# Mixer projections: a split-precision fp32r path for the dq0 weight unit, with helpers that make high and low parts of weights and activations

A Trainium2 kernel in Tile, reviewed for correctness before it was run.

## The reference

~~~python
import math
import jax
import jax.numpy as jnp
from jax import lax
import numpy as np
D_MODEL = 1024
BATCH = 1
SEQ = 256
DEPTH = 2
HEAD_DIM = 64
GROUP_HEADS = 4
GROUP_WIDTH = GROUP_HEADS * HEAD_DIM
N_GROUPS = 4
D_MIX = N_GROUPS * GROUP_WIDTH
NSA_HEADS = GROUP_HEADS
GDN_HEADS = GROUP_HEADS
MLSTM_HEADS = GROUP_HEADS
CMP_STRIDE = 16
CMP_BLOCK = 2 * CMP_STRIDE
CMP_HIDDEN = 256
SLC_BLOCK = 64
N_SLC = 16
N_LOCAL_SLC = 2
WINDOW = 512
Q_BLOCK = 128
FORCE = 1e6
N_BUCKETS = 32
MAX_DISTANCE = 128
SC_WIDTH = 3
GDN_CONV = 4
GDN_CHUNK = 64
MLSTM_CHUNK = 64
D_FF = 2816
N_SUBLAYERS = 3
EPS = 1e-6
IN_LAYOUT = (
    ("a_q", GROUP_WIDTH), ("a_k_cmp", HEAD_DIM), ("a_v_cmp", HEAD_DIM),
    ("a_k_slc", HEAD_DIM), ("a_v_slc", HEAD_DIM), ("a_k_win", HEAD_DIM), ("a_v_win", HEAD_DIM),
    ("a_gate", 3 * NSA_HEADS),
    ("b_b", GROUP_WIDTH), ("b_c", GROUP_WIDTH), ("b_x", GROUP_WIDTH),
    ("c_q", GROUP_WIDTH), ("c_k", GROUP_WIDTH), ("c_v", GROUP_WIDTH),
    ("c_beta", GDN_HEADS), ("c_alpha", GDN_HEADS), ("c_z", GROUP_WIDTH),
    ("d_q", GROUP_WIDTH), ("d_k", GROUP_WIDTH), ("d_v", GROUP_WIDTH),
    ("d_i", MLSTM_HEADS), ("d_f", MLSTM_HEADS), ("d_o", GROUP_WIDTH),
)
D_IN = sum(s for _, s in IN_LAYOUT)
kernel_name = "hymba_style_nsa_conv_gdn_mlstm_macaron"
def rms_norm(x, g):
    xf = x.astype(jnp.float32)
    y = xf * lax.rsqrt(jnp.mean(xf * xf, axis=-1, keepdims=True) + EPS)
    return (y * g).astype(x.dtype)
def l2_norm(x):
    xf = x.astype(jnp.float32)
    return (xf * lax.rsqrt(jnp.sum(xf * xf, axis=-1, keepdims=True) + EPS)).astype(x.dtype)
def adaln_pre(h, g, shift, scale):
    return rms_norm(h, g) * (1 + scale) + shift
def swiglu(h, w13, w2):
    a, b = jnp.split(h @ w13, 2, axis=-1)
    return (jax.nn.silu(a) * b) @ w2
def causal_dwconv(x, w):
    K, C = w.shape
    return lax.conv_general_dilated(
        x, w[:, None, :], window_strides=(1,), padding=[(K - 1, 0)],
        dimension_numbers=("NWC", "WIO", "NWC"), feature_group_count=C)
def masked_softmax(logits, mask):
    l = jnp.where(mask, logits.astype(jnp.float32), -1e30)
    m = jnp.max(l, axis=-1, keepdims=True)
    e = jnp.where(mask, jnp.exp(l - m), 0.0)
    return e / jnp.maximum(jnp.sum(e, axis=-1, keepdims=True), 1e-30)
def t5_bucket(dist):
    n = jnp.maximum(dist, 0)
    max_exact = N_BUCKETS // 2
    nf = jnp.maximum(n, 1).astype(jnp.float32)
    large = max_exact + (jnp.log(nf / max_exact) / math.log(MAX_DISTANCE / max_exact)
                         * (N_BUCKETS - max_exact)).astype(jnp.int32)
    large = jnp.minimum(large, N_BUCKETS - 1)
    return jnp.where(n < max_exact, n, large)
def nsa_mixer(q, k_cmp, v_cmp, k_slc, v_slc, k_win, v_win, gate_raw, q_norm_g, k_norm_g,
              cmp_pos, cmp_k_w1, cmp_k_w2, cmp_v_w1, cmp_v_w2, t5_table):
    B, T = q.shape[0], q.shape[1]
    dt = q.dtype
    H, dh = NSA_HEADS, HEAD_DIM
    scale = dh ** -0.5
    q = rms_norm(q.reshape(B, T, H, dh), q_norm_g) * scale
    k_slc = rms_norm(k_slc, k_norm_g)
    k_win = rms_norm(k_win, k_norm_g)
    t = jnp.arange(T)
    nc = T // CMP_STRIDE - 1
    def compress(kv, w1, w2):
        ch = kv.reshape(B, T // CMP_STRIDE, CMP_STRIDE, dh)
        blocks = jnp.concatenate([ch[:, :-1], ch[:, 1:]], axis=2) + cmp_pos
        hid = jax.nn.silu(blocks.reshape(B, nc, CMP_BLOCK * dh) @ w1)
        return hid @ w2
    kc = rms_norm(compress(k_cmp, cmp_k_w1, cmp_k_w2), k_norm_g)
    vc = compress(v_cmp, cmp_v_w1, cmp_v_w2)
    cmp_end = jnp.arange(nc) * CMP_STRIDE + CMP_BLOCK - 1
    cmp_dist = t[:, None] - cmp_end[None, :]
    cmp_bias = t5_table[t5_bucket(cmp_dist)].transpose(2, 0, 1)
    cmp_logits = jnp.einsum("bthd,bnd->bhtn", q, kc) + cmp_bias
    p_cmp = masked_softmax(cmp_logits, cmp_dist >= 0)
    o_cmp = jnp.einsum("bhtn,bnd->bthd", p_cmp.astype(dt), vc)
    nblk = T // SLC_BLOCK
    n_sel = min(N_SLC, nblk)
    ci = np.arange(nc)[:, None]
    bj = np.arange(nblk)[None, :]
    overlap = ((ci * CMP_STRIDE < (bj + 1) * SLC_BLOCK)
               & (ci * CMP_STRIDE + CMP_BLOCK > bj * SLC_BLOCK)).astype(np.float32)
    score = jnp.sum(p_cmp, axis=1) @ jnp.asarray(overlap)
    cur = (t // SLC_BLOCK)[:, None]
    blk = jnp.arange(nblk)[None, :]
    forced = (blk == 0) | ((cur - blk >= 0) & (cur - blk < N_LOCAL_SLC))
    score = jnp.where(forced, FORCE, score)
    score = jnp.where(blk <= cur, score, -FORCE)
    _, sel_idx = lax.top_k(score, n_sel)
    ks_blocks = k_slc.reshape(B, nblk, SLC_BLOCK, dh)
    vs_blocks = v_slc.reshape(B, nblk, SLC_BLOCK, dh)
    kw_p = jnp.pad(k_win, ((0, 0), (WINDOW, 0), (0, 0)))
    vw_p = jnp.pad(v_win, ((0, 0), (WINDOW, 0), (0, 0)))
    nq = T // Q_BLOCK
    J = n_sel * SLC_BLOCK
    def qblock(i):
        s = i * Q_BLOCK
        qb = lax.dynamic_slice_in_dim(q, s, Q_BLOCK, axis=1)
        tq = s + jnp.arange(Q_BLOCK)
        kwb = lax.dynamic_slice_in_dim(kw_p, s, WINDOW + Q_BLOCK, axis=1)
        vwb = lax.dynamic_slice_in_dim(vw_p, s, WINDOW + Q_BLOCK, axis=1)
        kpos = s - WINDOW + jnp.arange(WINDOW + Q_BLOCK)
        wd = tq[:, None] - kpos[None, :]
        wmask = (wd >= 0) & (wd < WINDOW) & (kpos[None, :] >= 0)
        wl = jnp.einsum("bqhd,bkd->bhqk", qb, kwb) + t5_table[t5_bucket(wd)].transpose(2, 0, 1)
        o_w = jnp.einsum("bhqk,bkd->bqhd", masked_softmax(wl, wmask).astype(dt), vwb)
        idx = lax.dynamic_slice_in_dim(sel_idx, s, Q_BLOCK, axis=1)
        ksel = jax.vmap(lambda kb, ib: kb[ib])(ks_blocks, idx)
        vsel = jax.vmap(lambda vb, ib: vb[ib])(vs_blocks, idx)
        spos = idx[..., None] * SLC_BLOCK + jnp.arange(SLC_BLOCK)
        sd = (tq[None, :, None, None] - spos).reshape(B, Q_BLOCK, J)
        sl = jnp.einsum("bqhd,bqnsd->bhqns", qb, ksel).reshape(B, H, Q_BLOCK, J)
        sl = sl + t5_table[t5_bucket(sd)].transpose(0, 3, 1, 2)
        ps = masked_softmax(sl, (sd >= 0)[:, None]).astype(dt)
        o_s = jnp.einsum("bhqj,bqjd->bqhd", ps, vsel.reshape(B, Q_BLOCK, J, dh))
        return o_w, o_s
    o_win, o_slc = lax.map(qblock, jnp.arange(nq))
    o_win = o_win.transpose(1, 0, 2, 3, 4).reshape(B, T, H, dh)
    o_slc = o_slc.transpose(1, 0, 2, 3, 4).reshape(B, T, H, dh)
    g = jax.nn.sigmoid(gate_raw.reshape(B, T, H, 3))
    o = g[..., 0:1] * o_cmp + g[..., 1:2] * o_slc + g[..., 2:3] * o_win
    return o.reshape(B, T, GROUP_WIDTH)
def short_conv_mixer(b_gate, c_gate, xs, conv_w):
    return b_gate * causal_dwconv(c_gate * xs, conv_w)
def to_chunks(a, L):
    B, T, H = a.shape[:3]
    a = a.reshape((B, T // L, L, H) + a.shape[3:])
    return a.transpose((1, 0, 3, 2) + tuple(range(4, a.ndim)))
def from_chunks(a):
    N, B, H, L, d = a.shape
    return a.transpose(1, 0, 3, 2, 4).reshape(B, N * L, H, d)
def chunk_gated_delta_rule(q, k, v, g, beta):
    f32 = jnp.float32
    L = GDN_CHUNK
    q, k, v = (to_chunks(a.astype(f32), L) for a in (q, k, v))
    g = to_chunks(g.astype(f32), L)
    beta = to_chunks(beta.astype(f32), L)
    gc = jnp.cumsum(g, axis=-1)
    incl = jnp.tril(jnp.ones((L, L), bool))
    strict = jnp.tril(jnp.ones((L, L), bool), -1)
    seg = jnp.exp(jnp.where(incl, gc[..., :, None] - gc[..., None, :], -jnp.inf))
    kb = k * beta[..., None]
    a_mat = jnp.where(strict, jnp.einsum("nbhid,nbhjd->nbhij", kb, k) * seg, 0.0) + jnp.eye(L, dtype=f32)
    rhs = jnp.concatenate([v * beta[..., None], kb * jnp.exp(gc)[..., None]], axis=-1)
    sol = lax.linalg.triangular_solve(a_mat, rhs, left_side=True, lower=True, unit_diagonal=True)
    u, w = sol[..., :HEAD_DIM], sol[..., HEAD_DIM:]
    qk = jnp.einsum("nbhid,nbhjd->nbhij", q, k) * seg
    q_dec = q * jnp.exp(gc)[..., None]
    k_dec = k * jnp.exp(gc[..., -1:] - gc)[..., None]
    g_tot = jnp.exp(gc[..., -1])
    def step(S, inp):
        u_c, w_c, qd_c, kd_c, qk_c, gt_c = inp
        v_new = u_c - jnp.einsum("bhlk,bhkv->bhlv", w_c, S)
        o = jnp.einsum("bhlk,bhkv->bhlv", qd_c, S) + jnp.einsum("bhij,bhjv->bhiv", qk_c, v_new)
        S = S * gt_c[..., None, None] + jnp.einsum("bhlk,bhlv->bhkv", kd_c, v_new)
        return S, o
    S0 = jnp.zeros(u.shape[1:3] + (HEAD_DIM, HEAD_DIM), f32)
    _, o = lax.scan(step, S0, (u, w, q_dec, k_dec, qk, g_tot))
    return from_chunks(o)
def gated_deltanet(q, k, v, beta_raw, alpha_raw, z, conv_w, A_log, dt_bias, norm_g):
    B, T = q.shape[0], q.shape[1]
    qkv = jax.nn.silu(causal_dwconv(jnp.concatenate([q, k, v], axis=-1), conv_w))
    q, k, v = (a.reshape(B, T, GDN_HEADS, HEAD_DIM) for a in jnp.split(qkv, 3, axis=-1))
    q = l2_norm(q) * HEAD_DIM ** -0.5
    k = l2_norm(k)
    beta = jax.nn.sigmoid(beta_raw)
    g = -jnp.exp(A_log) * jax.nn.softplus(alpha_raw + dt_bias)
    o = chunk_gated_delta_rule(q, k, v, g, beta).astype(z.dtype)
    o = rms_norm(o, norm_g) * jax.nn.silu(z.reshape(B, T, GDN_HEADS, HEAD_DIM))
    return o.reshape(B, T, GROUP_WIDTH)
def mlstm_chunkwise(q, k, v, i_pre, f_pre):
    f32 = jnp.float32
    L = MLSTM_CHUNK
    q, k, v = (to_chunks(a.astype(f32), L) for a in (q, k, v))
    log_i = to_chunks(i_pre.astype(f32), L)
    log_f = to_chunks(jax.nn.log_sigmoid(f_pre.astype(f32)), L)
    b = jnp.cumsum(log_f, axis=-1)
    incl = jnp.tril(jnp.ones((L, L), bool))
    log_w = jnp.where(incl, b[..., :, None] - b[..., None, :] + log_i[..., None, :], -jnp.inf)
    m_intra = jnp.max(log_w, axis=-1)
    log_w_end = b[..., -1:] - b + log_i
    m_end = jnp.max(log_w_end, axis=-1)
    qk = jnp.einsum("nbhid,nbhjd->nbhij", q, k)
    def step(carry, inp):
        C, n, m = carry
        q_c, k_c, v_c, b_c, lw_c, mi_c, lwe_c, me_c, qk_c = inp
        log_inter = b_c + m[..., None]
        m_t = jnp.maximum(log_inter, mi_c)
        w_inter = jnp.exp(log_inter - m_t)
        s = qk_c * jnp.exp(lw_c - m_t[..., None])
        num = (w_inter[..., None] * jnp.einsum("bhlk,bhkv->bhlv", q_c, C)
               + jnp.einsum("bhij,bhjv->bhiv", s, v_c))
        den = w_inter * jnp.einsum("bhlk,bhk->bhl", q_c, n) + jnp.sum(s, axis=-1)
        h = num / jnp.maximum(jnp.abs(den), jnp.exp(-m_t))[..., None]
        m_new = jnp.maximum(b_c[..., -1] + m, me_c)
        w_old = jnp.exp(b_c[..., -1] + m - m_new)
        w_new = jnp.exp(lwe_c - m_new[..., None])
        C = w_old[..., None, None] * C + jnp.einsum("bhl,bhlk,bhlv->bhkv", w_new, k_c, v_c)
        n = w_old[..., None] * n + jnp.einsum("bhl,bhlk->bhk", w_new, k_c)
        return (C, n, m_new), h
    Bsz, H = q.shape[1], q.shape[2]
    carry0 = (jnp.zeros((Bsz, H, HEAD_DIM, HEAD_DIM), f32), jnp.zeros((Bsz, H, HEAD_DIM), f32),
              jnp.zeros((Bsz, H), f32))
    _, h = lax.scan(step, carry0, (q, k, v, b, log_w, m_intra, log_w_end, m_end, qk))
    return from_chunks(h)
def mlstm_mixer(q, k, v, i_raw, f_raw, o_raw, f_bias, norm_g):
    B, T = q.shape[0], q.shape[1]
    heads = lambda a: a.reshape(B, T, MLSTM_HEADS, HEAD_DIM)
    h = mlstm_chunkwise(heads(q), heads(k) * HEAD_DIM ** -0.5, heads(v), i_raw, f_raw + f_bias)
    h = rms_norm(h.astype(q.dtype), norm_g) * jax.nn.sigmoid(heads(o_raw))
    return h.reshape(B, T, GROUP_WIDTH)
def setup_inputs(seed: int = 0) -> dict:
    key = jax.random.key(seed)
    ks = jax.random.split(key, 32)
    L, D, F = DEPTH, D_MODEL, D_FF
    nrm = lambda k, shape, s: jax.random.normal(k, shape, jnp.float32) * s
    dt = jnp.exp(jax.random.uniform(ks[22], (L, GDN_HEADS), jnp.float32, math.log(1e-3), math.log(1e-1)))
    return {
        "x": nrm(ks[0], (BATCH, SEQ, D), 1.0),
        "c": nrm(ks[1], (BATCH, D), 1.0),
        "ada_w": nrm(ks[2], (L, D, 3 * N_SUBLAYERS * D), 0.5 * D ** -0.5),
        "ada_b": nrm(ks[3], (L, 3 * N_SUBLAYERS * D), 0.02),
        "norm_g": 1.0 + nrm(ks[4], (L, N_SUBLAYERS, D), 0.02),
        "ffn1_w13": nrm(ks[5], (L, D, 2 * F), D ** -0.5),
        "ffn1_w2": nrm(ks[6], (L, F, D), F ** -0.5),
        "ffn2_w13": nrm(ks[7], (L, D, 2 * F), D ** -0.5),
        "ffn2_w2": nrm(ks[8], (L, F, D), F ** -0.5),
        "w_in": nrm(ks[9], (L, D, D_IN), D ** -0.5),
        "b_in": nrm(ks[10], (L, D_IN), 0.02),
        "q_norm_g": 1.0 + nrm(ks[11], (L, HEAD_DIM), 0.02),
        "k_norm_g": 1.0 + nrm(ks[12], (L, HEAD_DIM), 0.02),
        "cmp_pos": nrm(ks[13], (L, CMP_BLOCK, HEAD_DIM), 0.1),
        "cmp_k_w1": nrm(ks[14], (L, CMP_BLOCK * HEAD_DIM, CMP_HIDDEN), (CMP_BLOCK * HEAD_DIM) ** -0.5),
        "cmp_k_w2": nrm(ks[15], (L, CMP_HIDDEN, HEAD_DIM), CMP_HIDDEN ** -0.5),
        "cmp_v_w1": nrm(ks[16], (L, CMP_BLOCK * HEAD_DIM, CMP_HIDDEN), (CMP_BLOCK * HEAD_DIM) ** -0.5),
        "cmp_v_w2": nrm(ks[17], (L, CMP_HIDDEN, HEAD_DIM), CMP_HIDDEN ** -0.5),
        "t5_table": nrm(ks[18], (N_BUCKETS, NSA_HEADS), 0.5),
        "sc_conv_w": nrm(ks[19], (L, SC_WIDTH, GROUP_WIDTH), SC_WIDTH ** -0.5),
        "gdn_conv_w": nrm(ks[20], (L, GDN_CONV, 3 * GROUP_WIDTH), GDN_CONV ** -0.5),
        "gdn_A_log": jnp.log(jax.random.uniform(ks[21], (L, GDN_HEADS), jnp.float32, 1.0, 16.0)),
        "gdn_dt_bias": dt + jnp.log(-jnp.expm1(-dt)),
        "gdn_norm_g": 1.0 + nrm(ks[23], (L, HEAD_DIM), 0.02),
        "mlstm_f_bias": 3.0 + jax.random.uniform(ks[24], (L, MLSTM_HEADS), jnp.float32, 0.0, 3.0),
        "mlstm_norm_g": 1.0 + nrm(ks[25], (L, HEAD_DIM), 0.02),
        "mix_norm_g": 1.0 + nrm(ks[26], (L, 2, GROUP_WIDTH), 0.02),
        "w_out": nrm(ks[27], (L, D_MIX, D), D_MIX ** -0.5),
    }
def reference(x, c, ada_w, ada_b, norm_g, ffn1_w13, ffn1_w2, ffn2_w13, ffn2_w2, w_in, b_in,
              q_norm_g, k_norm_g, cmp_pos, cmp_k_w1, cmp_k_w2, cmp_v_w1, cmp_v_w2, t5_table,
              sc_conv_w, gdn_conv_w, gdn_A_log, gdn_dt_bias, gdn_norm_g, mlstm_f_bias,
              mlstm_norm_g, mix_norm_g, w_out):
    B, T, D = x.shape
    names = [n for n, _ in IN_LAYOUT]
    splits = np.cumsum([s for _, s in IN_LAYOUT])[:-1].tolist()
    cond = jax.nn.silu(c)
    for l in range(DEPTH):
        mod = (cond @ ada_w[l] + ada_b[l]).reshape(B, N_SUBLAYERS, 3, 1, D)
        h = adaln_pre(x, norm_g[l, 0], mod[:, 0, 0], mod[:, 0, 1])
        x = x + 0.5 * mod[:, 0, 2] * swiglu(h, ffn1_w13[l], ffn1_w2[l])
        h = adaln_pre(x, norm_g[l, 1], mod[:, 1, 0], mod[:, 1, 1])
        p = dict(zip(names, jnp.split(h @ w_in[l] + b_in[l], splits, axis=-1)))
        y_a = nsa_mixer(p["a_q"], p["a_k_cmp"], p["a_v_cmp"], p["a_k_slc"], p["a_v_slc"],
                        p["a_k_win"], p["a_v_win"], p["a_gate"], q_norm_g[l], k_norm_g[l],
                        cmp_pos[l], cmp_k_w1[l], cmp_k_w2[l], cmp_v_w1[l], cmp_v_w2[l], t5_table)
        y_b = short_conv_mixer(p["b_b"], p["b_c"], p["b_x"], sc_conv_w[l])
        y_c = gated_deltanet(p["c_q"], p["c_k"], p["c_v"], p["c_beta"], p["c_alpha"], p["c_z"],
                             gdn_conv_w[l], gdn_A_log[l], gdn_dt_bias[l], gdn_norm_g[l])
        y_d = mlstm_mixer(p["d_q"], p["d_k"], p["d_v"], p["d_i"], p["d_f"], p["d_o"],
                          mlstm_f_bias[l], mlstm_norm_g[l])
        y = jnp.concatenate([rms_norm(y_a, mix_norm_g[l, 0]), rms_norm(y_b, mix_norm_g[l, 1]), y_c, y_d],
                            axis=-1)
        x = x + mod[:, 1, 2] * (y @ w_out[l])
        h = adaln_pre(x, norm_g[l, 2], mod[:, 2, 0], mod[:, 2, 1])
        x = x + 0.5 * mod[:, 2, 2] * swiglu(h, ffn2_w13[l], ffn2_w2[l])
    return x
_drawn_inputs = setup_inputs
def setup_inputs(seed=0):
    import zlib
    import numpy as np
    out = dict(_drawn_inputs(seed))
    spreads = {}
    factors = {'norm_g': 4.25,
     'b_in': 3.872,
     'q_norm_g': 8.0,
     'k_norm_g': 8.0,
     'cmp_pos': 3.688,
     'gdn_A_log': 4.054,
     'gdn_norm_g': 8.0,
     'mlstm_norm_g': 46.956,
     'mix_norm_g': 29.128}
    for name, (base, spread) in spreads.items():
        noise = np.random.default_rng([zlib.crc32(name.encode()), seed]).standard_normal(out[name].shape)
        drawn = base * np.exp(spread * noise) if base else spread * noise
        out[name] = jnp.asarray(drawn.astype(out[name].dtype))
    for name, factor in factors.items():
        out[name] = (out[name] * factor).astype(out[name].dtype)
    return out
~~~

## The kernel before

This version passed the check below.

Parts that the change does not touch are left out, as marked.

~~~python
import math
from contextlib import ExitStack
import numpy as np
import concourse.bass as bass
import concourse.tile as tile
from concourse import mybir
from concourse._compat import with_exitstack
F32 = mybir.dt.float32
F32R = mybir.dt.float32r
AF = mybir.ActivationFunctionType
ALU = mybir.AluOpType
I32 = mybir.dt.int32
AX = mybir.AxisListType
PSUM = bass.MemoryType.PSUM
DRAM = bass.MemoryType.DRAM
D = 1024
T = 256
L = 2
FF = 2816
NF = FF // 128
KD = D // 128
EPS = 1e-6
NEG = -float(2 ** 100)
ATANH = (0.3333334, 0.19999347, 0.14310312, 0.10697134, 0.12204702)
LAYOUT = (
# ... lines 26 to 30 left out
COLS = {}
# ... lines 32 to 37 left out
FEAT = [("k0", _half("c_k", 0)), ("k1", _half("c_k", 1)), ("q0", _half("c_q", 0)), ("q1", _half("c_q", 1)),
        ("v0", _half("c_v", 0)), ("v1", _half("c_v", 1)), ("z0", _half("c_z", 0)), ("z1", _half("c_z", 1)),
        ("dq0", _half("d_q", 0)), ("dq1", _half("d_q", 1)), ("dk0", _half("d_k", 0)), ("dk1", _half("d_k", 1)),
        ("o0", _half("d_o", 0)), ("o1", _half("d_o", 1)), ("aq0", _half("a_q", 0)), ("aq1", _half("a_q", 1)),
        ("ksw", np.concatenate([COLS["a_k_slc"], COLS["a_k_win"]])),
# ... lines 43 to 45 left out
FIDX = {n: i for i, (n, _) in enumerate(FEAT)}
FCOL = dict(FEAT)
TOKA = np.concatenate([COLS["c_alpha"], COLS["d_f"], COLS["c_beta"],
                       COLS["a_gate"].reshape(4, 3).T.reshape(-1), COLS["d_i"], COLS["a_v_slc"], COLS["a_v_win"]])
NTA = len(TOKA)
PL = {}
# ... lines 52 to 57 left out
NPL = _o
NP0 = PL["gconv"][0]
ADA_ORDER = []
# ... lines 61 to 64 left out
CO = {}
# ... lines 66 to 71 left out
NCO = _o
def _constants():
# ... lines 74 to 87 left out
    put("fold", np.tile(np.eye(32)[:, :16], (4, 1)))
# ... lines 89 to 100 left out
def _layout(i):
    f = {k: np.asarray(v) for k, v in i.items()}
    a = {}
    def chunks(w):
        return w.reshape(w.shape[0] // 128, 128, -1)
    a["xT"] = np.ascontiguousarray(f["x"][0].T.reshape(KD, 128, T).transpose(1, 0, 2))
    a["cb"] = np.ascontiguousarray(np.broadcast_to(f["c"].reshape(1, D), (128, D)))
    aw = f["ada_w"].transpose(0, 2, 1).reshape(L, 3, 3, 8, 128, D)
# ... lines 109 to 111 left out
    for n in ("ffn1", "ffn2"):
        w = np.empty((L, NF, 3, 128, 8, 128), np.float32)
        for l in range(L):
            for h in range(2):
                w[l, :, h] = f[n + "_w13"][l][:, h * FF:(h + 1) * FF].reshape(KD, 128, NF, 128).transpose(2, 1, 0, 3)
            w[l, :, 2] = f[n + "_w2"][l].reshape(NF, 128, 8, 128)
        a[n] = w.reshape(L, NF, 3, 128, 1024)
    wi = f["w_in"].reshape(L, KD, 128, -1).transpose(0, 2, 1, 3)
    a["winf"] = np.stack([wi[:, :, :, c].reshape(L, 128, 1024) for _, c in FEAT], 1)
    td = np.concatenate([wi[..., TOKA], wi[..., COLS["d_v"]]], -1)
# ... lines 122 to 156 left out
def trunk(ctx: ExitStack, tc: tile.TileContext, a: dict, out: bass.AP, dbg=None):
# ... lines 158 to 175 left out
    const = ctx.enter_context(tc.tile_pool(name="const", bufs=1))
    wk = ctx.enter_context(tc.tile_pool(name="wk", bufs=1))
    pp = ctx.enter_context(tc.tile_pool(name="pp", bufs=1, space=PSUM))
    dp = ctx.enter_context(tc.tile_pool(name="dp", bufs=1, space=DRAM))
    BUFS = {"tc": 8, "tp": 8, "td": 4, "ta": 5, "tk": 2, "ty": 4, "smc": 12, "sma5": 1, "smd": 12, "sma": 10, "raw": 4,
            "wh": 3, "wl": 3, "bg": 3, "bx": 3, "gp": 2, "th": 5}
    PBUFS = {"ab": 2, "c": 3, "y": 3}
    def mm(o, lhsT, rhs, start=True, stop=True):
        return pe.matmul(o, lhsT, rhs, start=start, stop=stop, skip_group_check=True)
    tr = pe.transpose
    def P(name, tag):
        return pp.tile([128, 512], F32, tag=tag, bufs=PBUFS[tag], name=name)
    def TT(name, tag, dtype=F32):
        return wk.tile([128, 512], dtype, tag=tag, bufs=BUFS[tag], name=name)
    def SM(shape, name, tag, dtype=F32):
        return wk.tile(shape, dtype, tag=tag, bufs=BUFS[tag], name=name)
    def BG(name, tag="bg"):
        return wk.tile([128, 1024], F32, tag=tag, bufs=BUFS[tag], name=name)
    def split_into(hi, lo, x, eng=dve):
        act.copy(hi, x)
        eng.tensor_tensor(lo, x, hi.bitcast(F32), op=ALU.subtract)
        return hi, lo
    def split(x, shape, name, tags, eng=dve):
        hi = wk.tile(shape, F32R, tag=tags[0], bufs=BUFS[tags[0]], name=name + "h")
        lo = wk.tile(shape, F32R, tag=tags[1], bufs=BUFS[tags[1]], name=name + "l")
        return split_into(hi, lo, x, eng)
    def split_y(x, name):
        t = wk.tile([128, 2, 512], F32R, tag="ty", bufs=BUFS["ty"], name=name)
        return split_into(t[:, 0], t[:, 1], x)
    unit_no = [0]
    def raw_unit(src, n, name, tag="raw"):
        r = BG(name, tag)[:, :n]
        sync.dma_start(r, src)
        return r
    def unit(src, n, name, wide=False, eng=dve, tag="raw"):
        i = unit_no[0] = unit_no[0] + 1
        r = raw_unit(src, n, name, tag)
        return split(r, [128, n], name, ("bg", "bx") if wide and i % 2 else ("wh", "wl"), eng)
    def mm3(o, a_, b_, ca, cb, start, stop):
        mm(o, a_[0][ca], b_[0][cb], start=start, stop=False)
        mm(o, a_[0][ca], b_[1][cb], start=False, stop=False)
        mm(o, a_[1][ca], b_[0][cb], start=False, stop=stop)
    def ROW(name, dtype=F32):
        return wk.tile([4, T], dtype, tag="th", bufs=BUFS["th"], name=name)
    def F(name, tag):
        return wk.tile([128, T], F32, tag=tag, bufs=BUFS[tag], name=name)
    def order(inst, after):
        tc.add_manual_dep(inst.ins, after.ins.name,
# ... lines 224 to 228 left out
    xT = const.tile([128, KD, T], F32, name="xT")
    hH = const.tile([128, KD, T], F32R, name="hH")
    hL = const.tile([128, KD, T], F32R, name="hL")
    hT = (hH, hL)
    cond = const.tile([128, D], F32, name="cond")
    par0 = const.tile([128, L, NP0], F32, name="par0")
    cst = const.tile([128, NCO], F32, name="cst")
# ... lines 236 to 244 left out
    PAR = {}
    def load_par(l, after=None):
        PAR[l] = wk.tile([128, NPL - NP0], F32, tag="par", bufs=1, name=f"par{l}")
# ... lines 248 to 253 left out
    onesR = const.tile([128, 128], F32R, name="onesR")
    ones = onesR.bitcast(F32)
    act.activation(onesR, ident, AF.Identity, bias=1.0, scale=0.0)
    cstR = const.tile([128, 384], F32R, name="cstR")
    identR, sltR, negR = (cstR[:, 128 * i:128 * i + 128] for i in range(3))
    upad = const.tile([128, 2, 2 + T], F32, name="upad")
    rsS = const.tile([128, T], F32, name="rsS")
    vaug = const.tile([128, 2, 2, 65], F32, name="vaug")
    Ec = const.tile([128, 2, 4, 32], F32, name="Ec")
    hev = const.tile([128, 2, 4, 32], F32, name="hev")
    Vb = const.tile([128, 4, 65], F32, name="Vb")
    kcb = const.tile([128, 30], F32, name="kcb")
    mod = const.tile([128, L, 72], F32, name="mod")
    modA = const.tile([128, L, 3, 8], F32, name="modA")
    modS = const.tile([128, L, 3, 8], F32, name="modS")
    modG = const.tile([128, L, 3, 8], F32, name="modG")
# ... lines 270 to 284 left out
    def ada_load(q, tag):
        if ada_next[0] < 72 * L:
            l, i = divmod(ada_next[0], 72)
            ada_next[0] += 1
            w = BG(f"aw{l}_{i}", tag)
            q.dma_start(w, a["adaw"][l, i])
            ada_ahead.append((w, l, i))
    def ada_use(after=None, each=False):
        if not ada_ahead:
            return
        w, l, i = ada_ahead.pop(0)
        r = dve.scalar_tensor_tensor(w, w, 1.0, cond, op0=ALU.mult, op1=ALU.mult, accum_out=mod[:, l, i:i + 1])
        if after is not None:
# ... lines 298 to 308 left out
    BT = const.tile([128, 4, T], F32, name="BT")
    dvaug = const.tile([128, 2, 4, 65], F32, name="dvaug")
    CB = const.tile([128, 2, 4, 15], F32, name="CB")
    t5 = const.tile([33, 4], F32, name="t5")
    rowt = dp.tile([2, 4, 512], F32, name="rowt")
    tab = dp.tile([15, 4, 512], F32, name="tab")
    tabr = dp.tile([128, 4, 512], F32, name="tabr")
# ... lines 316 to 326 left out
    def late_table(after):
        act.copy(cstR, cst[:, 0:384])
        dve.tensor_copy(Vb[:, :, 64], C("blk"))
        for i in range(2):
            p = P(f"tb{i}", "c")
            mm(p[:4], t5, oh[i])
            s = TT(f"tbs{i}", "tc")
            act.copy(s[:4], p[:4])
            pool.dma_start(rowt[i], s[:4])
        pool.dma_start(tab, rowt[0:1].to_broadcast([15, 4, 512]))
# ... lines 337 to 347 left out
    LATE = {5: late_loads, 8: late_table, 14: late_bias, 15: lambda g: par_consts(g)}
    gk = const.tile([128, L], F32, name="gk")
    nA = const.tile([128, L, 4], F32, name="nA")
    hb = const.tile([128, L, 24], F32, name="hb")
    hgn = const.tile([128, L, 2], F32, name="hgn")
# ... lines 353 to 391 left out
    def summed(k):
        pool.tensor_tensor(norm["sq"][0], norm["sq"][0], norm["sq"].pop(k), op=ALU.add)
    hF = []
    def hf32(k):
        return hF[k // 4][:, k % 4]
    def early_activations(l, s):
        hF[:] = [wk.tile([128, 4, T + 1], F32, tag="ty", bufs=BUFS["ty"], name=f"hF{l}{s}{i}") for i in range(2)]
    def scaled(l, s, k):
        act.activation(hf32(k)[:, :T], xT[:, k], AF.Copy, scale=modA[:, l, s, k:k + 1])
    def shifts(l, s, k0=0, k1=KD):
        for k in range(k0, k1, 4):
            n = min(k1, k + 4) - k
            act.copy(hF[k // 4][:, k % 4:k % 4 + n, T:T + 1], modS[:, l, s, k:k + n, None])
    def normed_f(l, k):
        act.activation(hf32(k)[:, :T], hs.pop(k), AF.Identity, bias=modS[:, l, 1, k:k + 1])
    def token_sums(l, s):
        ms = norm["ms"] = P(f"ms{l}{s}", "y")
# ... lines 409 to 419 left out
    def token_kept():
        act.copy(rsS, norm["rs"])
    hs = {}
    def normed_x(l, s, k):
        hs[k] = F(f"h{k}", "td")
        r = dve.scalar_tensor_tensor(hs[k], xT[:, k], modA[:, l, s, k:k + 1], rsS, op0=ALU.mult, op1=ALU.mult)
        if "ada" in norm:
            order(r, norm.pop("ada"))
    def normed_hi(l, s, k):
        act.activation(hH[:, k, :T], hs[k], AF.Identity, bias=modS[:, l, s, k:k + 1])
    def normed_lo(l, s, k):
        dve.scalar_tensor_tensor(hL[:, k, :T], hs.pop(k), modS[:, l, s, k:k + 1], hH[:, k, :T].bitcast(F32),
                                 op0=ALU.add, op1=ALU.subtract)
    def normed(l, s):
        for k in range(KD):
            normed_x(l, s, k)
            normed_hi(l, s, k)
            if k > 1:
                normed_lo(l, s, k - 2)
        normed_lo(l, s, KD - 2)
        normed_lo(l, s, KD - 1)
    def early_banks():
        return [P(f"e{i}", ("c", "c", "c", "ab", "ab", "y")[i])[:, :T + 1] for i in range(6)]
    def early_step(ps, ws, group, k):
        for i in group:
            mm(ps[i], ws[i][:, 128 * k:128 * k + 128], hf32(k), start=(k == 0), stop=(k == KD - 1))
    def grown(p, l, s, d):
        c = d % 2
        dve.scalar_tensor_tensor(xT[:, d], p[:, c * T:c * T + T], modG[:, l, s, d:d + 1], xT[:, d],
                                 op0=ALU.mult, op1=ALU.add)
    def finish(y, last, l, s, nxt):
# ... lines 451 to 455 left out
        for i in range(4):
            last(i)
        for d in range(KD):
            grown(y[d // 2], l, s, d)
            if nxt is None:
# ... lines 461 to 466 left out
    TAIL, AHEAD, PRE = 1, 2, 3
    ROOT, SPREAD = 9, 14
    ALL = slice(None)
    ETAG = {(0, 0): "raw", (0, 1): "raw", (1, 0): "wh", (1, 1): "wl", (2, 0): "bg", (2, 1): "bx"}
    class Half:
# ... lines 472 to 479 left out
        def piece(self, f, i, j):
            t = ("bg", "bx") if (f + i) % 2 else ("wh", "wl")
            return wk.tile([128, 1024], F32R, tag=t[j], bufs=BUFS[t[j]], name=f"w{f}_{i}" + "hl"[j])
        def high(self, f, i):
            h = self.piece(f, i, 0)
            self.part[f, i] = self.part[f, i], h
            act.copy(h, self.part[f, i][0])
        def low(self, f, i, eng):
            r, h = self.part.pop((f, i))
            o = self.piece(f, i, 1)
            eng.tensor_tensor(o, r, h.bitcast(F32), op=ALU.subtract)
            self.W[f, i] = h, o
        def unit(self, f, parts=range(3), eng=dve, tag="raw"):
            if f < NF:
                for i in parts:
                    self.load(f, i, tag)
                    self.high(f, i)
                    self.low(f, i, eng)
        def early(self, blocks, k):
            if self.e is None:
# ... lines 500 to 514 left out
        def gated_hi(self, f):
            self.G[f] = wk.tile([128, 2, T], F32R, tag="tp", bufs=BUFS["tp"], name=f"g{f}")
            act.copy(self.G[f][:, 0], self.sl[f][:, :T])
        def gated_lo(self, f):
            g = self.G[f]
            dve.tensor_tensor(g[:, 1], self.sl.pop(f)[:, :T], g[:, 0].bitcast(F32), op=ALU.subtract)
            self.G[f] = g[:, 0], g[:, 1]
        def up(self, f, p, half, k, start):
            mm3(p[:, half * T:half * T + T], self.W[f, half], hT, (ALL, slice(128 * k, 128 * k + 128)), (ALL, k), start, k == KD - 1)
        def gated(self, f, p):
            sl = self.sl[f] = F(f"sl{f}", "td")
# ... lines 526 to 530 left out
        def down(self, f, d):
            mm3(self.y[d // 2][:, (d % 2) * T:(d % 2) * T + T], self.W[f, 2], self.G[f], (ALL, slice(128 * d, 128 * d + 128)),
                (ALL, ALL), f == 0 and d % 2 == 0, f == NF - 1)
        def last(self, i):
            for f in range(NF - TAIL, NF):
                self.down(f, 2 * i)
                self.down(f, 2 * i + 1)
        def start(self, first):
            l, s = self.l, self.s
            if first:
                early_activations(l, s)
                self.first_loads()
                for e in (pe, dve, act):
                    e.switch(True)
                for k in range(KD):
                    ada_use(each=True)
                    ada_use(each=True)
# ... lines 548 to 573 left out
            else:
                for k in range(KD):
                    for i in range(2 * PRE) if k > 3 else range(4):
                        self.early((i,), k)
# ... lines 578 to 601 left out
        def first_loads(self):
# ... lines 603 to 608 left out
            for f in range(PRE):
                for i in range(2):
                    self.W[f, i] = BG(f"we{f}_{i}", ("wh", "wl", "bg", "bx", "wh", "wl")[2 * f + i])
            def weights(c):
                for f in range(PRE):
                    for i in range(2):
                        queued(self.W[f, i][:, 512 * c:512 * c + 512], self.src[self.l, f, i][:, 512 * c:512 * c + 512])
            for k in range(KD):
                for j in range(2):
                    w = BG(f"aw0_{ada_next[0]}", ("raw", "raw", "bg", "bx")[(2 * k + j) % 4])
                    queued(w, a["adaw"][0, ada_next[0]])
                    ada_ahead.append((w, 0, ada_next[0]))
# ... lines 621 to 625 left out
        def run(self, n_ada, first=False):
            FT = ("c", "ab", "c", "c") if first else ("c", "c", "ab", "c")
            done = 0
            for f in range(PRE, NF):
# ... lines 630 to 632 left out
                for half in range(2):
                    for k in range(KD):
                        self.up(f, p, half, k, start=(k == 0))
                g = self.gated(f, p)
                i, m = f - PRE - 1, NF - 5 - PRE
                ada_step(n_ada * (i + 1) // m - n_ada * i // m if 0 <= i < m else 0, g, sync if first else pool)
                if first and f in LATE:
                    LATE[f](g)
                if f == PRE:
                    self.y = [P(f"y{i}", "y" if i < 3 else "ab") for i in range(4)]
                while done < max(f - 1 - (f == PRE), 0) and done < NF - TAIL:
                    for d in range(8):
                        self.down(done, d)
                    done += 1
            while done < NF - TAIL:
                for d in range(8):
                    self.down(done, d)
                done += 1
    def mixer(l, a1, a2):
        held = {}
        def bcol(n):
            i = FIDX[n]
            return PA(l, "bin")[:, i:i + 1]
        def hbcol(n):
            i = FIDX[n]
            return hb[:, l, i:i + 1]
        WORD = (0, 2)
        ready, live = {}, {}
        units = ["k0", "k1", "q0", "q1", "v0", "v1", "aq0", "aq1", "td0", "td1", "td2", "td3", "ksw", "kvc", "dq0", "dq1",
                 "b0", "b1", "c0", "c1", "x0", "x1", "h0", "h1", "dk0", "dk1", "h2", "h3", "h4", "o0", "h5", "h6", "h7", "o1",
                 "wo2", "wo3", "z0", "z1", "wo6", "wo7", "wo0", "wo1", "wo4", "wo5"]
        def load(tag):
            n = units.pop(0)
            i, d = n[:-1], n[-1]
            src, w = {"td": ("wtd", 2 * (NTA + 256)), "h": ("cw1", 1024), "wo": ("wout", 1024)}.get(i, ("winf", 1024))
            ready[n] = raw_unit(a[src][l, FIDX[n] if src == "winf" else int(d)], w, "w" + n, tag)
            live[n] = tag
        def used(n):
            tag = live.pop(n)
            if units and not (tag in ("bg", "bx") or list(live.values()).count(tag) >= CAP[tag]):
                load(tag)
        CAP = {"raw": 4, "wh": 3, "wl": 3}
        def take(*names):
            return [ready.pop(n) for n in names]
        def biased(o, i, n):
            return act.activation(o, i, AF.Identity, bias=bcol(n))
        def tanh_half(o, i, n):
            return act.activation(o, i, AF.Tanh, bias=hbcol(n), scale=0.5)
        def hf(t, u):
            return t[:, u * T:u * T + T]
        def v2(t):
            return t.rearrange("p (j t) -> p j t", j=2)
        def v4(t):
            return t.rearrange("p (h i) -> p h i", h=4)
        def hr(u):
            return slice(64 * u, 64 * u + 64)
        def v8(t):
            return t.rearrange("p (t h d) -> p t h d", t=2, h=4)
        def turn_back(nt, name, tag):
            p = P(name, tag)
            for t in range(2):
                for j in range(2):
                    tr(p[:, j * T + t * 128:j * T + t * 128 + 128], nt[:, t * T + j * 128:t * T + j * 128 + 128], ident)
            return p
        negb = negR[:, None, :].to_broadcast([128, 4, 128])
        idb = ident[:, None, :].to_broadcast([128, 4, 128])
        def mb(n, w=128):
            return C(n)[:, None, :].to_broadcast([128, 4, w])
        tok = kr = qr = DQ = DK = og = zb = zS = cs = bs = None
        ALL = slice(None)
        Y, wo = {}, {}
        def outp(p, g, d, u, start, stop):
            mm(p[:, (d % 2) * T:(d % 2) * T + T], wo[g][u][:, 128 * d:128 * d + 128], Y[g][:, u * T:u * T + T], start, stop)
            if d == KD - 1:
                used(f"wo{2 * g + u}")
        def placed_on(n, u, o):
            nonlocal tok, kr, qr, DQ, DK, og, zb, zS, cs, bs
            m = n + str(u)
            if n == "k":
                kr = TT("kr", "tp") if u == 0 else kr
                biased(hf(kr, u), o, ("ksw", "kvc")[u])
            elif n == "aq":
                qr = TT("qr", "tp") if u == 0 else qr
                biased(hf(qr, u), o, m)
            elif n == "dq":
                DQ = TT("DQ", "tp") if u == 0 else DQ
                biased(hf(DQ, u), o, m)
            elif n == "dk":
                DK = TT("DK", "tp") if u == 0 else DK
                dve.tensor_scalar(hf(DK, u), o, bcol(m), 0.125, op0=ALU.add, op1=ALU.mult)
            elif n == "o":
                og = TT("og", "tp") if u == 0 else og
                tanh_half(hf(og, u), o, m)
            elif n == "z":
                zb, zS = (TT("zb", "td"), TT("zS", "tp")) if u == 0 else (zb, zS)
                biased(hf(zb, u), o, m)
                tanh_half(hf(zS, u), o, m)
            elif n == "c":
                cs = TT("cs", "tp") if u == 0 else cs
                biased(hf(cs, u), o, m)
            elif n == "x":
                dve.scalar_tensor_tensor(upad[:, u, 2:], o, bcol(m), hf(cs, u), op0=ALU.add, op1=ALU.mult)
            elif n == "b":
                bs = TT("bs", "tp") if u == 0 else bs
                biased(hf(bs, u), o, m)
        def dense(name):
            banks = held["banks"]
# ... lines 740 to 747 left out
                    return
                for i in range(4):
                    p = banks[f"{name}.{i}"] = P(f"pw{g}{i}", "ab")
                    for d in (2 * i, 2 * i + 1):
                        for u in range(2):
                            outp(p, g, d, u, u == 0, u == 1)
                            yield
                return
            w, = take(name)
            n, u = {"ksw": ("k", 0), "kvc": ("k", 1)}.get(name) or (name[:-1], int(name[-1]))
            if n == "td":
                if u == 0:
                    for t in range(2):
                        banks[f"td{t}"] = P(f"p_td{t}", "ab")
                c = NTA + 256
                for t in range(2):
                    for k in range(2):
                        mm(banks[f"td{t}"][:, :c], hf32(2 * u + k)[:, t * 128:t * 128 + 128], w[:, k * c:k * c + c],
                           start=(u == 0 and k == 0), stop=(u == 3 and k == 1))
                        if t and k:
                            used(name)
                        yield
                return
            if u == 0:
                banks[n] = P("hid" if n == "h" else f"p_{name}", "ab")
            p = banks[n]
            if n == "h":
                s, q = divmod(u, 4)
                for c in range(4):
                    mm(p[32 * c:32 * c + 32, T * s:T * s + T], held["MV"][:, s, 4 * q + c], w[:, c * 256:c * 256 + 256],
                       start=(u == 0), stop=(q == 3))
                    if c == 3:
                        used(name)
                    yield
            else:
                for k in range(KD):
                    mm(hf(p, u), w[:, 128 * k:128 * k + 128], hf32(k)[:, :T], start=(k == 0), stop=(k == KD - 1))
                    if k == KD - 1:
                        used(name)
                    yield
        held["banks"], going = {}, {}
        def step(name, n=1):
            if name not in going:
                going[name] = dense(name)
            for _ in range(n):
                next(going[name], None)
        def token_major(t):
            nonlocal tok
            if tok is None:
                tok = wk.tile([128, 2, NTA], F32, tag="tok", name="tok")
            dve.tensor_add(tok[:, t], held["banks"][f"td{t}"][:, :NTA], PA(l, "tokb"))
        def token_major_v(t):
            dve.tensor_add(dvaug[:, t, :, 0:64], held["banks"][f"td{t}"][:, NTA:NTA + 256].rearrange("p (h d) -> p h d", h=4),
                           PA(l, "dvb").rearrange("p (h d) -> p h d", h=4))
        def placed_on_all(n):
            p = held["banks"].pop(n)
            if n[0] == "W":
                i = int(n[-1])
                grown(p, l, 1, 2 * i)
                grown(p, l, 1, 2 * i + 1)
            elif n == "h":
                held["hidS"] = wk.tile([128, 512], F32, tag="hid", bufs=1, name="hidS")
                act.copy(held["hidS"], p)
            else:
                for u in range(2):
                    placed_on(n, u, hf(p, u))
        for i, n in enumerate(("gn", "mn")):
            dve.tensor_scalar(hgn[:, l, i:i + 1], PA(l, n), 0.5, None, op0=ALU.mult)
        early_activations(l, 1)
        for tag in ("raw", "raw", "raw", "raw", "wh", "wl", "wh", "wl", "bg", "bx", "wh", "wl"):
            load(tag)
        CAP["raw"] = 0
        pe6, W6 = early_banks(), {}
        z = po = None
        def undone(j):
            n = ("k0", "k1", "q0", "q1", "v0", "v1")[j]
            if j % 2 == 0:
                cvs[n[0]] = TT("cv" + n[0], "tc")
            o = hf(cvs[n[0]], j % 2)
            sh = held["sh" + n] = SM([128, 1], "sh" + n, "smd")
            dve.tensor_mul(o, pe6[j][:, :T], rsS)
            dve.tensor_add(sh, pe6[j][:, T:], bcol(n))
        def padded(n, u):
            conv_in(n, u, held[f"sh{n}{u}"], hf(cvs[n], u))
        sil, cvs = {}, {}
        KQ = BG("KQ").rearrange("p (j c t) -> p j c t", j=2, c=2)
        def conv_in(n, u, bias, src):
            if u == 0:
                held["gp" + n] = wk.tile([128, 2, 3 + T], F32, tag="gp", bufs=BUFS["gp"], name="gp" + n)
                pool.memset(held["gp" + n][:, :, 0:3], 0.0)
            act.activation(held["gp" + n][:, u, 3:], src, AF.Identity, bias=bias)
        def taps(n, u):
            j = 2 * "kqv".index(n) + u
            gp, o = held["gp" + n], hf(cvs[n], u)
            w = PA(l, "gconv")[:, 4 * j:4 * j + 4]
            dve.tensor_scalar(o, gp[:, u, 0:T], w[:, 0:1], None, op0=ALU.mult)
# ... lines 844 to 848 left out
        def silu(n):
            dve.scalar_tensor_tensor(sil[n], sil[n], 1.0, v2(cvs[n]), op0=ALU.add, op1=ALU.mult)
        AP0 = [BG(f"AP0{q}", "bx").rearrange("p (u c i) -> p u c i", u=2, c=2) for q in range(2)]
        AP1 = BG("AP1", "bx").rearrange("p (h c i) -> p h c i", h=4, c=2)
        def kq(h):
            r = hr(h % 2)
# ... lines 855 to 865 left out
        def kr_scaled(u):
            for q in range(2):
                h = 2 * q + u
                dve.scalar_tensor_tensor(AP1[:, h], held["kr", u][:, q], Dk[:, 1, h:h + 1],
                                         seg1[:, h, None, :].to_broadcast([128, 2, 128]), op0=ALU.mult, op1=ALU.mult)
        W0 = v4(BG("W0"))
        W1 = v4(TT("W1", "td"))
        As, Ti, Tt, Qs = [None, None], [None, None], [None, None], [None, None]
        def four(name, lhs, rhs, plus=False):
            p = P(name, "c")
            for h in range(4):
                s = slice(h * 128, h * 128 + 128)
                mm(p[:, s], lhs[:, s], rhs(s), start=not plus or h == 0, stop=not plus)
            if plus:
# ... lines 880 to 914 left out
        def inv_w(t):
            if level[t] == 128:
                Tt[t] = TT(f"Tt{t}", "tc")
                act.copy(Tt[t], p_at[t])
            else:
                Tt[t] = wk.tile([128, 2, 3 + T], F32, tag="gp", bufs=BUFS["gp"], name=f"Tt{t}")[:, 0, :T]
                act.copy(Tt[t], p_at[t][:, :T])
        def inv_q(t):
            p_q[t] = P(f"q{t}", "c")
# ... lines 924 to 929 left out
        def inv_n(t):
            Tn[t] = TT(f"T{t}", "tc")
            act.copy(ordered(Tn[t], level[t], 1), halves(Ti[t][:, T:], level[t]))
        def inv_t(t):
            p_tq[t] = P(f"tq{t}", "c")
# ... lines 935 to 964 left out
        def biases(b, t, u):
            n = 128 * (t + 1)
            if u == 0:
                E = v4(TT(f"E{b}{t}", "ta")) if t == 0 else v4(BG(f"E{b}{t}", "raw"))
# ... lines 969 to 977 left out
        def raised(b, t, u):
            E = Es[b, t]
# ... lines 980 to 985 left out
        def kept(b, t, s):
            pt = Pts[b, t, s] = TT(f"pt{b}{t}{s}", "ta")
            act.copy(pt, held["et", b, t, s])
        def attended(b, t):
            p = held["pv", b, t] = P(f"pv{t}{b + 1}", "y")
# ... lines 991 to 995 left out
        def early(group, k):
            early_step(pe6, W6, group, k)
            if k == KD - 1:
                for i in group:
                    used(("k0", "k1", "q0", "q1", "v0", "v1")[i])
# ... lines 1001 to 1124 left out
        dve.tensor_scalar(z8[:, :, 4:8], z8[:, :, 4:8], -1.0, None, op0=ALU.mult)
        ex = SM([128, 2, 24], "ex", "smc")
        dve.scalar_tensor_tensor(ex[:, :, 0:8], z8, -1.0, z8, op0=ALU.mult, op1=ALU.min)
        dve.tensor_scalar(ex[:, :, 8:24], tok[:, :, 8:24], -1.0, 60.0, op0=ALU.mult, op1=ALU.min)
        token_major_v(1)
        step("ksw", 7)
        ada_use()
        ada_load(sync, "raw")
        tanh_of("q")
        step("kvc", 2)
        taps("k", 0)
        step("kvc", 4)
        ada_use()
        ada_load(sync, "raw")
        act.activation(ex, ex, AF.Exp)
        step("kvc")
        lt = SM([128, 2, 8], "lt", "smc")
        dve.tensor_scalar(lt, ex[:, :, 0:8], 2.0, None, op0=ALU.add)
        dve.reciprocal(lt, lt)
        dve.tensor_mul(lt, ex[:, :, 0:8], lt)
        lq = SM([128, 2, 8], "lq", "smc")
        dve.tensor_mul(lq, lt, lt)
        lp = SM([128, 2, 8], "lp", "smc")
        dve.tensor_scalar(lp, lq, ATANH[-1], None, op0=ALU.mult)
        for n in ATANH[-2::-1]:
            dve.scalar_tensor_tensor(lp, lp, n, lq, op0=ALU.add, op1=ALU.mult)
        dve.scalar_tensor_tensor(lp, lp, 1.0, lt, op0=ALU.add, op1=ALU.mult)
        sp = SM([128, 2, 8], "sp", "smc")
        dve.tensor_scalar(sp, z8, 0.0, None, op0=ALU.max)
        dve.scalar_tensor_tensor(sp, lp, 2.0, sp, op0=ALU.mult, op1=ALU.add)
        gl = SM([128, 2, 4], "gl", "smc")
        dve.tensor_mul(gl, sp[:, :, 0:4], nA[:, l, None, :].to_broadcast([128, 2, 4]))
        glh = SM([128, 2, 4], "glh", "smc", F32R)
        gll = SM([128, 2, 4], "gll", "smc", F32R)
        padded("k", 1)
        step("kvc")
        step("dq0", 2)
        step("dq0", 5)
        ada_use()
        ada_load(sync, "raw")
        ob = SM([128, 2, 16], "ob", "smc")
        dve.tensor_scalar(ob, ex[:, :, 8:24], 1.0, None, op0=ALU.add)
        lf = SM([128, 2, 4], "lf", "smd")
        dve.tensor_scalar(lf, sp[:, :, 4:8], -1.0, None, op0=ALU.mult)
        placed_on_all("k")
        act.copy(glh, gl)
        p_bc = P("bc", "y")
        mm(p_bc[:, 0:8], C("ut"), lf.rearrange("p t h -> p (t h)"), stop=False)
        mm(p_bc[:, 4:8], ones, lf[:, 0], start=False)
        step("dq0")
        step("dq1", 4)
        step("dq1")
        taps("k", 1)
        step("dq1")
        ada_use()
        ada_load(sync, "raw")
        step("b0")
        bb = SM([128, 2, 4], "bb", "smd")
        dve.tensor_copy(bb, p_bc[:, :8].rearrange("p (t h) -> p t h", t=2))
        aa = SM([128, 2, 4], "aa", "smd")
        na = SM([128, 2, 4], "na", "smd")
        dve.tensor_tensor(na, bb, tok[:, :, 24:28], op=ALU.subtract)
        dve.tensor_tensor(aa, tok[:, :, 24:28], bb, op=ALU.subtract)
        step("b0")
        step("dq1")
        step("b0")
        sqa = TT("sqa", "ta")
        act.activation(sqa, qr, AF.Square)
        sk = F("sqkk", "ta")
        act.activation(sk, kr[:, :T], AF.Square)
        step("b0")
        dve.tensor_tensor(gll, gl, glh.bitcast(F32), op=ALU.subtract)
        step("dq1")
        p_ms = P("msq", "y")
# ... lines 1199 to 1234 left out
        decays(1)
        seg0 = BG("seg0").rearrange("p (h i) -> p h i", h=4)
        seg1 = v4(TT("seg1", "tc"))
        p_sg = [None, None]
# ... lines 1239 to 1279 left out
        KB = TT("KB", "tk").rearrange("p (b t) -> p b t", b=2)
# ... lines 1281 to 1284 left out
        MV = wk.tile([128, 2, 16, 32], F32, tag="ty", bufs=BUFS["ty"], name="MV")
# ... lines 1286 to 1301 left out
        ada_load(sync, "raw")
        act.copy(nMs[0], negM)
        step("c1", 3)
        kr_()
        for b in range(2):
            act.copy(KB[hr(1 - b), b], KB[hr(b), b])
        kr_scaled(0)
        kq(3)
# ... lines 1310 to 1344 left out
        biases(0, 1, 1)
        dve.tensor_tensor(nMs[1], negM, nMs[0].bitcast(F32), op=ALU.subtract)
        squares("q")
        inv_a(1)
# ... lines 1349 to 1368 left out
        em = SM([128, 2, 4], "em", "smd")
        dve.tensor_tensor(em, p_nm[:, 0:8].rearrange("p (t h) -> p t h", t=2), bb, op=ALU.subtract)
        inv_start(0)
        step("h1")
# ... lines 1373 to 1412 left out
        def taps_b(u):
            w = PA(l, "sconv")[:, 3 * u:3 * u + 3]
            o = hf(cs, u)
            dve.tensor_scalar(o, upad[:, u, 0:T], w[:, 0:1], None, op0=ALU.mult)
            for i in range(1, 3):
# ... lines 1418 to 1532 left out
        yB = wk.tile([128, 512], F32, tag="ty", bufs=BUFS["ty"], name="yB")
        for u in range(2):
            dve.scalar_tensor_tensor(hf(yB, u), hf(cs, u), PA(l, "mixb")[:, u:u + 1], p_rb, op0=ALU.mult, op1=ALU.mult)
        dump("yB", yB)
        step("o0")
# ... lines 1538 to 1696 left out
        yD = wk.tile([128, 512], F32, tag="ty", bufs=BUFS["ty"], name="yD")
# ... lines 1698 to 1712 left out
        dve.tensor_scalar(mx, mx, NEG / 2, None, op0=ALU.max)
        dve.tensor_tensor(sc, sc, mx[:, :, :, None].to_broadcast([128, 2, 4, 15]), op=ALU.subtract)
        step("z0")
        step("z0")
# ... lines 1717 to 1739 left out
        pcs = F("pct", "ta")
        act.copy(pcs, p_ec[:, :T])
        gathered(1, 0)
        U = TT("U", "tc").rearrange("p (t h d) -> p t h d", t=2, h=4)
        p_u1 = P("u1", "c")
        for h in range(4):
            mm(p_u1[:, 64 * h:64 * h + 64], Tt[0][:, h * 128:h * 128 + 128], vp[:, 0, h])
        act.copy(U[:, 0], p_u1[:, :T].rearrange("p (h d) -> p h d", h=4))
        inv_u(1)
        def compressed(t):
# ... lines 1750 to 1766 left out
        step("W3")
        dve.tensor_tensor(vp[:, 1], vp[:, 1], p_r2[:, :T].rearrange("p (h d) -> p h d", h=4), op=ALU.subtract)
        gather(1, 0, held["pc", 1])
        yA = wk.tile([128, 512], F32, tag="ty", bufs=BUFS["ty"], name="yA")
# ... lines 1771 to 1776 left out
        for h in range(4):
            mm(p_u2[:, 64 * h:64 * h + 64], Tt[1][:, h * 128:h * 128 + 128], vp[:, 1, h])
        act.copy(U[:, 1], p_u2[:, :T].rearrange("p (h d) -> p h d", h=4))
        placed_on_all("W3.0")
        step("W3")
# ... lines 1782 to 1820 left out
        yC = wk.tile([128, 512], F32, tag="ty", bufs=BUFS["ty"], name="yC")
# ... lines 1822 to 1914 left out
def kernel(**inputs):
# ... lines 1916 to 1920 left out
    for name, arr in host.items():
        arrays[f"in_{name}_dram"] = arr
        aps[name] = nc.dram_tensor(f"in_{name}_dram", arr.shape, mybir.dt.from_np(arr.dtype), kind="ExternalInput").ap()
    out = nc.dram_tensor("out_0_dram", (128, KD, T), F32, kind="ExternalOutput").ap()
# ... lines 1925 to 1930 left out
~~~

## The change

The change moves the first half of the mLSTM query projection from plain fp32 matmuls to the three-product fp32r scheme that the FFN already uses. `both` fills `hH` and `hL` with the high and low parts of the normalised activations. `high` and `low` split the loaded weight, taking one staging buffer from the opposite weight tag and putting the remainder in place over the raw weight. `dense` then calls `mm3` whenever the unit it takes is a pair.

~~~diff
--- before.py
+++ after.py
@@ -671,8 +671,19 @@
             tag = live.pop(n)
             if units and not (tag in ("bg", "bx") or list(live.values()).count(tag) >= CAP[tag]):
                 load(tag)
         CAP = {"raw": 4, "wh": 3, "wl": 3}
+        parts = {}
+        def high(n):
+            parts[n] = BG(f"w{n}h", "wh" if live[n] == "wl" else "wl").bitcast(F32R)
+            act.copy(parts[n], ready[n])
+        def low(n):
+            o = ready[n].bitcast(F32R)
+            dve.tensor_tensor(o, ready[n], parts[n].bitcast(F32), op=ALU.subtract)
+            ready[n] = parts.pop(n), o
+        def both(k):
+            act.copy(hH[:, k], hf32(k)[:, :T])
+            dve.tensor_tensor(hL[:, k], hf32(k)[:, :T], hH[:, k].bitcast(F32), op=ALU.subtract)
         def take(*names):
             return [ready.pop(n) for n in names]
         def biased(o, i, n):
             return act.activation(o, i, AF.Identity, bias=bcol(n))
@@ -780,9 +791,12 @@
                         used(name)
                     yield
             else:
                 for k in range(KD):
-                    mm(hf(p, u), w[:, 128 * k:128 * k + 128], hf32(k)[:, :T], start=(k == 0), stop=(k == KD - 1))
+                    if isinstance(w, tuple):
+                        mm3(hf(p, u), w, hT, (ALL, slice(128 * k, 128 * k + 128)), (ALL, k), k == 0, k == KD - 1)
+                    else:
+                        mm(hf(p, u), w[:, 128 * k:128 * k + 128], hf32(k)[:, :T], start=(k == 0), stop=(k == KD - 1))
                     if k == KD - 1:
                         used(name)
                     yield
         held["banks"], going = {}, {}
@@ -1157,8 +1171,12 @@
         glh = SM([128, 2, 4], "glh", "smc", F32R)
         gll = SM([128, 2, 4], "gll", "smc", F32R)
         padded("k", 1)
         step("kvc")
+        for k in range(KD):
+            both(k)
+        high("dq0")
+        low("dq0")
         step("dq0", 2)
         step("dq0", 5)
         ada_use()
         ada_load(sync, "raw")
~~~

## The check

The check is the build for the chip, then a run in the instruction-level simulator with its race detector on. The run must end, and the outputs must be finite and agree with the reference within bounds. The ways it can end:

A. it passes
B. a data race: two accesses to the same memory (SBUF, PSUM or DRAM) that nothing orders, a PSUM bank conflict among them
C. a semaphore race: a wait that different increments can meet, or an increment or clear that is not ordered with a wait and can change what the wait sees
D. deadlock or hang: instructions wait on each other for ever, whether the build finds the cycle, the simulator stops, or the run times out
E. NaN or inf turns up in an output or on the way
F. wrong values: finite, but they differ from the reference by more than the check allows
G. a read of memory that was never written or still holds another tile's data, or an access out of bounds
H. the build refuses the kernel: no space, an operand or instruction that the hardware rules do not allow, or a check of the builder such as low-precision accumulation
I. the chip stops the program with an error

## The review, before the run

**Least trusted: the slot that `high("dq0")` asks for.** `BG(f"w{n}h", "wh" if live[n] == "wl" else "wl")` takes a slot from a tag with `bufs` 3. The prefetcher already fills that tag to `CAP = {"raw": 4, "wh": 3, "wl": 3}`, and `parts` is not counted in `live`.

Count of slots:
- The twelve first loads end with `wh` holding v0, aq0, td2 and `wl` holding v1, aq1, td3. `units` then starts at ksw, kvc, dq0, dq1, b0, b1, c0, c1.
- The raw units load nothing when used, because `CAP["raw"] = 0`. td0 and td1 sit in `bg`/`bx` and load nothing either.
- Each of v0, v1, aq0, aq1, td2, td3, ksw and kvc reloads the tag it frees. The visible kvc steps are 2+4+1+1 = 8, so `used("kvc")` has run just before `both`.
- That makes eight reloads: ksw through c1. With ksw and kvc finished, the live units are dq0, dq1, b0, b1, c0, c1, three per tag.

The tag opposite dq0 therefore holds three units from {dq1, b0, b1, c0, c1}. The likely case is dq0 in `wh` and dq1, b1, c1 in `wl`. All three loads come before `wdq0h` in code order, so `act.copy(parts[n], ready[n])` must wait until one of them is released.

Can any be released before dq0 runs?
- dq1 writes the other half of the same PSUM tile, `banks["dq"]`, which dq0 writes first. Two TensorE instructions on one bank of a tile get queue order only, in code order, so dq1 follows dq0.
- b0/b1 and c0/c1 write banks of tag `ab`, as does dq. Tiles of one tag get their first write in code order, so `p_b0` and `p_c0` cannot precede `p_dq0`.
- dq0's matmuls read `w[0]`, the tile still waiting for a slot.

The cycle is: `wdq0h` waits for a release by dq1, b or c; each of those waits for dq0's first matmul; that matmul waits for `wdq0h`. Swapping which tag holds dq0 changes nothing. Reordering ready work does not help, since none of the releasing work is ready. The one escape would be an omitted line that lowers `CAP` and leaves a slot empty. The visible lines show none, and the change adds none.

**Checked and sound:**
- `both`: ksw and kvc already read all eight `hf32(k)[:, :T]`, so the normalised values exist. `hH` and `hL` are const tiles, free between the two FFNs, and their accesses are tracked.
- `low` in place: the output bitcast covers exactly the input's bytes, same element size and step. It reads the raw weight after `high` has copied it, and the tracked write-after-read orders the two.
- Shapes: `w[i][:, 128k:128k+128]` is [128,128] and `hT[i][:, k]` is [128,256]. The output is half a bank.
- Accumulation: only the first product at k = 0 has `start`. dq0 takes 2+5+1 = 8 steps and completes before dq1 starts. The bank-wide flag clear described in the Trainium skill's "PSUM — Partial Sum Buffer" therefore cannot damage an open sum.
- `take` pops the pair after `low` has stored it, because the generator first runs at `step("dq0", 2)`.
- dtypes: the high weight part and both activation parts are written only through F32R views; the low weight part is too, but over a raw tile that a DMA filled through an F32 view, unlike in the FFN path. The dropped low×low product is negligible.
- Semaphores are generated, and the change adds none by hand.

Chances: A 8%, B 1%, C 1%, D 82%, E 1%, F 2%, G 1%, H 4%, I 0%.

Forecast: D

## The result

The version deadlocked.

~~~text
DeadlockException: Deadlock detected!
Tile par1_6380 (needed by I-6381, InstDMACopy from kernel.py::168) is waiting for a slot of tag 'par' of pool 'wk' (bufs=1); all of that tag's slots are held by par0_738.
Tile wx0_2854 (needed by I-2855, InstDMACopy from kernel.py::208) is waiting for a slot of tag 'wh' of pool 'wk' (bufs=3); all of that tag's slots are held by wb0_2719, wc0_2750, wdq0_2658.
Tile wdq0h_2812 (needed by I-2813, InstTensorCopy from kernel.py::168) is waiting for a slot of tag 'wl' of pool 'wk' (bufs=3); all of that tag's slots are held by wb1_2725, wc1_2794, wdq1_2683.
Tile aw0_52_2910 (needed by I-2911, InstDMACopy from kernel.py::290) is waiting for a slot of tag 'raw' of pool 'wk' (bufs=4); all of that tag's slots are held by aw0_48_2753, aw0_49_2768, aw0_50_2838, aw0_51_2867.
If the tiles on a line above must be live at the same time, raise bufs= for their tag or give some of them another tag.
  line 1943, in kernel: with tile.TileContext(nc) as tc:
~~~

## Why

**The fault.** `high` takes a new tile from a tag that the weight prefetcher has already filled:

`parts[n] = BG(f"w{n}h", "wh" if live[n] == "wl" else "wl").bitcast(F32R)`

Both tags have three slots (`"wh": 3, "wl": 3`), and `CAP` lets `used` keep three loaded units in each. `parts` is not counted in `live`, so no slot is kept for the high part.

**The count.** The first loads leave v0, aq0, td2 in `wh` and v1, aq1, td3 in `wl`. Each of these, then ksw and kvc, reloads its own tag when finished. The next eight units are ksw, kvc, dq0, dq1, b0, b1, c0 and c1. The visible `kvc` steps are 2 + 4 + 1 + 1 = 8, so `used("kvc")` loads c1 just before the added lines. With ksw and kvc gone, `wh` holds dq0, b0, c0 and `wl` holds dq1, b1, c1. The tool lists exactly these two sets.

**Code order and the cycle.** The loads of `wdq1_2683`, `wb1_2725` and `wc1_2794` come before `act.copy(parts[n], ready[n])`, which first writes `wdq0h_2812`. So the copy waits for one of those three holders. Each is released only after its own matmuls, and in the code all of those follow the first `step("dq0", 2)`:
- dq1 writes the other half of the bank that dq0 opens.
- b1 and c1 write banks of tag `ab` that are first written after `p_dq0`.

The matmuls of dq0 read the pair made from `wdq0h`. Hence the copy waits for dq1, b1 or c1, these wait for dq0, and dq0 waits for the copy.

**The other lines of the message.** `wx0_2854` is loaded when dq0 is finished. It waits for `wdq0`, `wb0` or `wc0`, loaded earlier and also stuck. `aw0_52_2910` and `par1_6380` come later in code than the blocked copy. They look like consequences, but the uses that hold the `raw` and `par` slots are not all visible.

**What takes no slot.** `both` writes the const tiles `hH` and `hL` and takes no slot. `low` works in place on the raw tile. The `mm3` branch takes no slot either, but it makes dq0's matmuls read the high part, which is the last edge of the cycle.

**Repair (none is shown; not run).** Move `high("dq0")` above the last `step("kvc")` before the `both` loop. `wl` then holds kvc, dq1 and b1. The copy waits for kvc, whose last matmul needs nothing from dq0. The load of c1 comes after `wdq0h` in code and waits for a slot that dq0 frees, and c1 is used after dq0. By this reading of the printed lines, that removes the cycle rather than silencing the check.

The tool's own advice is more slots or another tag. `"wl": 4` would leave a spare slot, but whether SBUF has the 4 KiB per partition is not shown. Lowering `CAP` would leave a unit less prefetched, and lines that are left out might then `take` a unit not yet loaded.

**Not settled.** The output does not say which edge holds dq1, b1 and c1 behind dq0: the shared bank, the order of tag `ab`, or an ordering in left-out lines (the code calls `e.switch(True)` on `pe`, `dve` and `act`). Nor does it show whether the values would have been right.

## On a chip

No program reaches the chip: the build raises `DeadlockException` when the `TileContext` closes. By the code as read, this is not an over-strict check: while the slots of a tag go out in code order and dq1, b1 and c1 stay behind dq0, three slots in `wl` leave none for the copy. Another code order, as in the repair above, is a different program. This rests on the tool message and the code; nothing was run on a chip.

## The review in hindsight

The review was right, and in the list of slot holders as well. The deciding step was to count the prefetcher's slots instead of reading the new helpers alone: "`parts` is not counted in `live`", then eight reloads from ksw through c1, giving three units per tag. Its likely case, "dq0 in `wh` and dq1, b1, c1 in `wl`", is the holder list that the tool printed.

The second deciding step was to ask whether any holder could be released before dq0 ran. The review closed dq1 through the shared `banks["dq"]` tile, and b and c through the order of first writes in tag `ab`. Without that step, a full tag might have meant no more than a delay.

It also noted the one escape, a left-out line that changes `CAP`; the tool's holder lists show that none helped. The `raw` and `par` lines of the message were not foreseen, but they come later in code than the blocked copy and do not bear on the letter. The output shows no flaw in the review, though it does not confirm which of the two ordering edges holds.

## What to carry to other kernels

When a change takes an extra tile from a tag that a prefetcher also fills, list the tiles that hold the tag's slots at that line in code order, and check that the prefetch limit counts the new tile. A full tag can be a mere delay only where some holder can be released without the new tile; if every holder's last reader has to wait for the new tile's own consumer, it is a deadlock. Where a tile is first written relative to the prefetch load that takes the last slot can matter as much as the number of slots.
